# A change to a kernel

A Trainium2 kernel in Tile. Each change is traced through the code before it is run; then its result is given, and at the end why.

## The inputs

From the reference program:

~~~python
D_MODEL = 1024
BATCH = 1
SEQ = 256
DEPTH = 2
GRID_W = 64
CTX_LEN = 256
HEAD_DIM = 64
FOURIER_GROUPS = 4
FOURIER_GROUP_CH = 64
FOURIER_W = FOURIER_GROUPS * FOURIER_GROUP_CH
G_HEADS = 8
G_KV = 2
G_GROUP = G_HEADS // G_KV
W_HEADS = 4
W_KV = 2
W_GROUP = W_HEADS // W_KV
WINDOW = 128
Q_BLOCK = 128
N_BRANCH = 3
SPLIT_SIZES = (FOURIER_W,
               G_HEADS * HEAD_DIM, G_KV * HEAD_DIM, G_KV * HEAD_DIM,
               W_HEADS * HEAD_DIM, W_KV * HEAD_DIM, W_KV * HEAD_DIM,
               N_BRANCH * D_MODEL)
IN_W = sum(SPLIT_SIZES)
ROPE_THETA = 10000.0
N_EXPERTS = 16
CAPACITY_FACTOR = 2
EXPERT_FF = D_MODEL
EPS = 1e-6
NEG_INF = -1e30
MEM_LEN = 256
RMS_EPS = 1e-6
ROPE_THETA_2 = 500000.0
ROPE_FRACTION = 4
MOBA_HEADS = 6
MOBA_DIM = 64
MOBA_BLOCK = 256
MOBA_TOPK = 3
MOBA_Q_BLOCK = 64
DIFF_HEADS = 4
DIFF_QK_DIM = 32
DIFF_V_DIM = 64
SB_HEADS = 6
SB_DIM = 64
XATTN_HEADS = 4
XATTN_DIM = 128
MOBA_W = MOBA_HEADS * MOBA_DIM
SB_W = SB_HEADS * SB_DIM
def setup_inputs(seed=0):
    out = dict(first_inputs(seed))
    for name, value in second_inputs(seed + 1).items():
        if name != "x":
            out[name + "_2"] = value
    return out
def setup_inputs(seed=0):
    import zlib
    import numpy as np
    out = dict(_drawn_inputs(seed))
    spreads = {}
    factors = {'b_ada': 3.779,
     'norm1_g': 4.07,
     'q_norm_g': 8.0,
     'k_norm_g': 8.0,
     'sink': 8.0,
     'norm2_g': 2.988,
     'attn_norm_g_2': 3.559,
     'diff_lambda_q1_2': 4.236,
     'diff_lambda_k1_2': 4.689,
     'diff_head_norm_g_2': 8.0,
     'xattn_norm_g_2': 8.0,
     'mem_norm_g_2': 8.0,
     'final_norm_g_2': 2.734}
    for name, (base, spread) in spreads.items():
        noise = np.random.default_rng([zlib.crc32(name.encode()), seed]).standard_normal(out[name].shape)
        drawn = base * np.exp(spread * noise) if base else spread * noise
        out[name] = __import__('jax').numpy.asarray(drawn.astype(out[name].dtype))
    for name, factor in factors.items():
        out[name] = (out[name] * factor).astype(out[name].dtype)
    return out
~~~

## The kernel

This version passes the check below. Parts that the changes do not touch are left out, as marked.

~~~python
import heapq
import math
from contextlib import ExitStack
import numpy as np
import concourse.bacc as bacc
import concourse.bass as bass
import concourse.tile as tile
from concourse import mybir
from concourse.bass_utils import run_bass_kernel_spmd
F32 = mybir.dt.float32
F32R = mybir.dt.float32r
BF16 = mybir.dt.bfloat16
# ... lines 13 to 16 left out
D = 1024
# ... lines 18 to 32 left out
BUFS = {"W": (2048, 4), "HH": (2048, 1), "HL": (2048, 1), "OH": (2048, 1), "OL": (2048, 1), "Z0": (2048, 1), "Z1": (2048, 1),
        "QA": (2048, 1), "QB": (1024, 1), "KX": (2048, 1), "KC": (2048, 1), "G0": (2048, 1), "G1": (2048, 1), "XC": (2048, 1),
        "DFT": (2048, 1), "S4": (1024, 3), "S2": (512, 5), "wh": (512, 3), "wl": (512, 3), "gb": (1024, 1),
# ... lines 36 to 40 left out
PSUM_TAGS = ("lin", "aux", "acc")
O_LF, O_GQ, O_GK, O_GV, O_WQ, O_WK, O_WV, O_GATE = 0, 256, 768, 896, 1024, 1280, 1408, 1536
def constants():
# ... lines 44 to 55 left out
    inv = (np.float32(10000.0) ** (-np.arange(0, 32, 2, dtype=np.float32) / np.float32(32))).astype(np.float32)
# ... lines 57 to 70 left out
    i16 = (np.float32(1.0) / (np.float32(500000.0) ** (np.arange(0, 16, 2, dtype=np.float32) / np.float32(16)))).astype(np.float32)
    i8 = (np.float32(1.0) / (np.float32(500000.0) ** (np.arange(0, 8, 2, dtype=np.float32) / np.float32(8)))).astype(np.float32)
# ... lines 73 to 81 left out
def extras(f):
    def cols(a):
        return a.reshape(-1, 128).T
    def rows(*a):
        return np.broadcast_to(np.concatenate([v.reshape(-1) for v in a]), (128, sum(v.size for v in a)))
# ... lines 87 to 93 left out
def reduction_pieces():
# ... lines 95 to 98 left out
    for _ in range(8):
        p = round(rest / lsb) * lsb
        M.append(float(p))
        rest, lsb = rest - p, lsb / 128
    rest, lsb = two_pi, Fraction(2) ** -9
    for _ in range(3):
        p = round(rest / lsb) * lsb
        Q.append(float(p))
        rest, lsb = rest - p, lsb / 4096
    return M, Q
class Buffer:
    def __init__(self, make, row=0, after=None):
        self.make, self.row, self.after = make, row, after
        self.tile = None
        self.seen, self.ops = [], []
    def get(self):
        if self.tile is None:
            self.tile = self.make()
        return self.tile
class View:
    def __init__(self, buf, ap):
        self.buf, self.ap = buf, ap
        self.shape, self.dtype = tuple(ap.shape), ap.dtype
# ... lines 122 to 125 left out
    def bitcast(self, dt):
        return View(self.buf, self.ap.bitcast(dt))
    def unsqueeze(self, i):
        return View(self.buf, self.ap.unsqueeze(i))
    def to_broadcast(self, shape):
        return View(self.buf, self.ap.to_broadcast(shape))
    def resolve(self):
        t = self.buf.get()
        if t.dtype != self.dtype:
            t = t.bitcast(self.dtype)
        return bass.AP(t.tensor, self.ap.offset, self.ap.ap)
class Plan:
    UNITS = ("tensor", "scalar", "vector", "gpsimd", "sync")
    class Unit:
        def __init__(self, plan, u, eng):
            self.plan, self.u, self.eng = plan, u, eng
# ... lines 142 to 154 stand in the diff
        row = v.buf.row
        if not row:
            return 0, 128, 1
        ap = v.ap
        key = (row, ap.offset, ap.ap)
        if key not in self.masks:
# ... lines 161 to 164 left out
            while dims and dims[-1][0] <= 8 * max(run, 1):
                st, n = dims.pop()
# ... lines 167 to 173 left out
            self.masks[key] = (p0, p0 + ap.ap[0][1], bits)
        return self.masks[key]
    @staticmethod
    def cost(u, name, outs, ins, kw):
        o = outs[0]
        n = math.prod(o.shape[1:])
# ... lines 180 to 207 stand in the diff
        i = len(self.ops)
        deps = set()
        for write, group in ((False, ins), (True, outs)):
            for v in group:
                if not isinstance(v, View):
                    continue
                p0, p1, bits = self.where(v)
                keep, found = [], False
                for e in v.buf.seen:
                    j, q0, q1, m, wr = e
                    hit = (write or wr) and q0 < p1 and p0 < q1 and m & bits
                    if hit and j != i:
                        deps.add(j)
                        found = True
                        if write and p0 <= q0 and q1 <= p1 and not m & ~bits:
                            continue
                    keep.append(e)
                keep.append((i, p0, p1, bits, write))
                v.buf.seen = keep
                if not found and v.buf.after is not None:
                    deps.update(v.buf.after.ops)
                v.buf.ops.append(i)
        deps.discard(i)
        if u == 1 and name == "activation":
            f = kw.get("func", args[2] if len(args) > 2 else None)
            g = self.GROUPS.get(f)
            if g:
                cur, ops, last = self.group
                if cur is None or g == cur or (g == "x" and cur in "tl") or (cur == "x" and g in "tl"):
                    self.group[0] = g if cur in (None, "x") else cur
                else:
# ... lines 239 to 291 stand in the diff
                if est[j] < end + lat:
# ... lines 293 to 300 stand in the diff
        back = [[] for _ in range(n)]
        for j in range(n):
            for i, lat in succ[j]:
# ... lines 304 to 326 stand in the diff
        return a.resolve() if isinstance(a, View) else a
class Net:
    def __init__(self, tc, A, out, ctx, dbg=None, stop=None):
        self.tc, self.nc, self.A, self.out = tc, Plan(tc.nc), A, out
        self.dbg, self.stop = dbg or {}, stop
        self.sp = ctx.enter_context(tc.tile_pool(name="g", bufs=1))
        self.pp = ctx.enter_context(tc.tile_pool(name="pp", bufs=1, space=bass.MemoryType.PSUM))
        self.bufs, self.turn = {}, {}
# ... lines 335 to 341 stand in the diff
            return self.slot(SHARED[tag][i % len(SHARED[tag])])
        n, count = BUFS[tag]
        i = self.turn.get(tag, 0)
        self.turn[tag] = i + 1
        psum = tag in PSUM_TAGS
        key = f"{tag}{i % count}"
        old = self.bufs.get(key)
        if old is None or tag in MIXED:
            pool, name = self.pp if psum else self.sp, f"{key}_{i}"
            old = self.bufs[key] = Buffer(lambda: pool.tile([128, n], F32, name=name, tag=key), 0 if psum else n, old)
        return View(old, bass.AP(self.A["consts"].tensor, 0, [[n, 128], [1, n]]))
    def t(self, shape, dt, tag):
        n = math.prod(shape[1:])
        v = self.slot(tag)[:shape[0], :n]
        if dt != F32:
            v = v.bitcast(dt)
        if len(shape) > 2:
            k = "abcde"[:len(shape) - 1]
            v = v.rearrange("p (%s) -> p %s" % (" ".join(k), " ".join(k)), **dict(zip(k, shape[1:])))
        return v
    def persist(self, shape, dt, name):
        t = self.sp.tile(shape, dt, name=name, tag=name)
        return View(Buffer(lambda: t, math.prod(shape[1:])), t)
# ... lines 365 to 372 left out
    def dump(self, key, src, idx):
        if key in self.dbg:
            self.nc.sync.dma_start(self.dbg[key][idx], src)
# ... lines 376 to 383 left out
        return v
    def step(self, n=None):
        for _ in range(self.bgrate if n is None else n):
            if self.bg:
# ... lines 388 to 408 stand in the diff
                if kc // 4 not in slots:
# ... lines 410 to 417 stand in the diff
        ws = self.split_stream(src, blocks, K, order)
        for n0 in blocks:
            ps = [self.lin_ps() for _ in range(2)]
            for kc in order:
                wh, wl = next(ws)
                for t in range(2):
                    s = slice(t * 128, t * 128 + 128)
                    self.mm3(ps[t], hi[:, kc, s], lo[:, kc, s], wh, wl, kc == order[0], kc == order[-1])
            for t in range(2):
                evac(t, n0 - c0, ps[t])
    def linear_T(self, hi, lo, src, c0, evac, K=8):
        nc = self.nc
        ps = [self.lin_ps() for _ in range(2)]
        ws = self.split_stream(src, [c0], K, list(range(K)))
        for kc in range(K):
            wh, wl = next(ws)
            for c in range(4):
                o = ps[c // 2][:, (c % 2) * 256:(c % 2) * 256 + 256]
                cs = slice(c * 128, c * 128 + 128)
                st = kc == 0 and c % 2 == 0
                nc.tensor.matmul(o, wh[:, cs], hi[:, kc, :], start=st, stop=False, skip_group_check=True)
                nc.tensor.matmul(o, wl[:, cs], hi[:, kc, :], start=False, stop=False, skip_group_check=True)
# ... lines 440 to 452 stand in the diff
        nc.gpsimd.tensor_scalar(out=r, in0=ssq, scalar1=1.0 / width, scalar2=EPS, op0=ALU.mult, op1=ALU.add)
        nc.gpsimd.tensor_tensor(out=r, in0=r, in1=self.mhalf[:, :n], op=ALU.pow)
        return r
    def rms(self, x, out):
        nc = self.nc
        for t in range(2):
            ssq = self.small(1, "ssq")
            if out[t] is x[t]:
# ... lines 461 to 469 left out
    def to_T(self, xn, a, b, hi=None, lo=None, full=None):
        nc = self.nc
        for c2 in range(0, 8, 2):
# ... lines 473 to 477 left out
            for c in range(2):
                ch = c2 + c
                sc = a[:, ch:ch + 1]
                bi = b[:, ch:ch + 1] if b is not None else None
                if hi is not None:
                    if bi is not None:
                        nc.scalar.activation(hi[:, ch, :], v[:, c], AF.Identity, bias=bi, scale=sc)
                    else:
                        nc.scalar.activation(hi[:, ch, :], v[:, c], AF.Copy, scale=sc)
# ... lines 487 to 489 left out
                if hi is None and c == 1:
                    nc.scalar.activation(f, v[:, c], AF.Identity, bias=bi, scale=sc)
                elif bi is not None:
                    nc.vector.tensor_scalar(out=f, in0=v[:, c], scalar1=sc, scalar2=bi, op0=ALU.mult, op1=ALU.add)
                else:
                    nc.vector.tensor_scalar(out=f, in0=v[:, c], scalar1=sc, scalar2=None, op0=ALU.mult)
                if hi is not None:
                    (nc.gpsimd if c else nc.vector).tensor_tensor(out=lo[:, ch, :], in0=f, in1=hi[:, ch, :].bitcast(F32), op=ALU.subtract)
    def split_T(self, src, hi, lo, c4):
        nc = self.nc
        for t in range(2):
# ... lines 501 to 505 left out
            nc.scalar.activation(hi[:, c4:c4 + 4, s], v, AF.Copy)
            nc.vector.tensor_tensor(out=lo[:, c4:c4 + 4, s], in0=v, in1=hi[:, c4:c4 + 4, s].bitcast(F32), op=ALU.subtract)
# ... lines 508 to 512 left out
    def sub_scaled(self, out, f, hi, scale):
        nc = self.nc
        if scale == 1.0:
            nc.vector.tensor_tensor(out=out, in0=f, in1=hi.bitcast(F32), op=ALU.subtract)
        else:
            nc.vector.scalar_tensor_tensor(out=out, in0=f, scalar=scale, in1=hi.bitcast(F32), op0=ALU.mult, op1=ALU.subtract)
    def split_evac(self, hi, lo, ps, scale=1.0):
        self.nc.scalar.activation(hi, ps, AF.Copy, scale=scale)
        self.sub_scaled(lo, ps, hi, scale)
    def sml(self, name, o=0, n=None):
        a, w = SMALL[name]
        return self.small_t[:, a + o:a + o + (w if n is None else n)]
    def setup(self):
        nc, A = self.nc, self.A
# ... lines 527 to 543 left out
        nc.vector.scalar_tensor_tensor(out=ct, in0=ct, scalar=1.0, in1=cc, op0=ALU.add, op1=ALU.mult)
# ... lines 545 to 553 left out
    def setup2(self):
        nc, A = self.nc, self.A
# ... lines 556 to 581 left out
        for i in range(2):
            nc.vector.tensor_tensor(out=lq[:, 2 * i], in0=lq[:, 2 * i], in1=lq[:, 2 * i + 1], op=ALU.mult)
            nc.vector.tensor_reduce(out=dots[:, i], in_=lq[:, 2 * i], axis=AX.X, op=ALU.add)
        nc.scalar.activation(dots, dots, AF.Exp)
        for l in range(2):
            li = self.lam_init(l)
            nc.vector.tensor_tensor(out=self.nlam[:, l:l + 1], in0=dots[:, 1, l:l + 1], in1=dots[:, 0, l:l + 1], op=ALU.subtract)
            nc.vector.tensor_scalar(out=self.nlam[:, l:l + 1], in0=self.nlam[:, l:l + 1], scalar1=-li, scalar2=None, op0=ALU.add)
# ... lines 590 to 598 left out
        def sub(out, src, k, piece):
            stt(out=out, in0=k, scalar=-piece, in1=src, op0=ALU.mult, op1=ALU.add)
        ts(out=k1, in0=ang, scalar1=1.0 / (2 * math.pi * 4096), scalar2=MAGIC, op0=ALU.mult, op1=ALU.add)
        ts(out=k1, in0=k1, scalar1=-MAGIC, scalar2=None, op0=ALU.add)
# ... lines 603 to 606 left out
        ts(out=k2, in0=a3, scalar1=1.0 / (2 * math.pi), scalar2=MAGIC, op0=ALU.mult, op1=ALU.add)
        ts(out=k2, in0=k2, scalar1=-MAGIC, scalar2=None, op0=ALU.add)
# ... lines 609 to 616 left out
        nc.vector.tensor_tensor(out=r, in0=r, in1=a3, op=ALU.add)
        PI = 3.1415925
        ts(out=k1, in0=r, scalar1=math.pi / 2, scalar2=None, op0=ALU.add)
        ts(out=k2, in0=k1, scalar1=math.pi, scalar2=None, op0=ALU.is_gt)
        sub(k1, k1, k2, 2 * math.pi)
# ... lines 622 to 631 left out
    @staticmethod
    def lam_init(l):
        return 0.8 - 0.6 * math.exp(-0.3 * l)
    def ada_units(self, l, rs):
# ... lines 636 to 638 left out
        for r in rs:
            box = {}
            def unit(r=r, k=0, box=box):
                if k == 0:
                    box["ps"] = self.acc_ps()
# ... lines 644 to 650 left out
            units += [lambda unit=unit, k=k: unit(k=k) for k in range(8)]
        return units
    def ada_finish(self, l, r, ps):
        nc = self.nc
        ev = self.t([128, 512], F32, "S2")
        nc.scalar.activation(ev, ps, AF.Copy)
        pt = self.aux_ps()
        v = pt.rearrange("p (i w) -> p i w", i=4)
        for i in range(4):
            nc.tensor.transpose(v[:, i], ev[:, i * 128:i * 128 + 128], self.ident)
        mod = self.modT[l]
        bcol = self.sml("b_ada", 48 * l, 48)
        for s in range(2):
# ... lines 664 to 666 left out
            nc.vector.tensor_tensor(out=o, in0=i0, in1=b, op=ALU.add)
        for s in range(2):
            if r == 0:
                nc.vector.scalar_tensor_tensor(out=self.A1[l][:, 0, s, :], in0=mod[:, 8:16, s], scalar=1.0,
                                               in1=self.sml("norm1_g", 8 * l, 8), op0=ALU.add, op1=ALU.mult)
                nc.vector.tensor_copy(self.B1[l][:, 0, s, :], mod[:, 0:8, s])
            if r == 2:
                nc.vector.scalar_tensor_tensor(out=self.A1[l][:, 1, s, :], in0=mod[:, 32:40, s], scalar=1.0,
                                               in1=self.sml("norm2_g", 8 * l, 8), op0=ALU.add, op1=ALU.mult)
                nc.vector.tensor_copy(self.B1[l][:, 1, s, :], mod[:, 24:32, s])
    def gate_bcast(self, l, s, first, tag="gb", scale=1.0):
        nc = self.nc
        g = self.t([128, D], F32, tag)
        for h in range(2):
# ... lines 681 to 685 left out
            nc.scalar.activation(g[:, h * 512:h * 512 + 512], ps, AF.Copy, scale=scale)
# ... lines 687 to 707 left out
    def rope_apply(self, out, z, ct, st, H):
# ... lines 709 to 717 left out
        nc.vector.tensor_tensor(out=out, in0=out, in1=t2, op=ALU.add)
    def head_rstd(self, z, H, d=64):
# ... lines 720 to 723 left out
        nc.vector.tensor_reduce(out=ss, in_=sq.rearrange("p (h d) -> p h d", h=H), axis=AX.X, op=ALU.add)
        return self.rstd(ss, H, d)
    def stack_q(self, qf, H, dst, t, scale=1.0):
        nc = self.nc
        hl = self.t([128, H, 2, 64], F32R, "S4")
        nc.scalar.activation(hl[:, :, 0, :], qf, AF.Copy, scale=scale)
        self.sub_scaled(hl[:, :, 1, :], qf, hl[:, :, 0, :], scale)
        f = hl.rearrange("p h a d -> p h (a d)")
        for h0 in range(0, H, 4):
# ... lines 733 to 736 left out
            self.evac(dst[:, h0:h0 + n, t * 128:t * 128 + 128], ps[:, :n * 128].rearrange("p (h c) -> p h c", h=n))
    def stack_k(self, kf, dsts, t):
        nc = self.nc
        H = kf.shape[1]
        for hs in range(0, H, 4):
            m = min(4, H - hs)
            hl = self.t([128, m, 4, 64], F32R, "S4")
            for j in range(2):
                nc.scalar.activation(hl[:, :, j, :], kf[:, hs:hs + m], AF.Copy)
            for j in range(2):
                nc.vector.tensor_tensor(out=hl[:, :, 2 + j, :], in0=kf[:, hs:hs + m], in1=hl[:, :, j, :].bitcast(F32), op=ALU.subtract)
            f = hl.rearrange("p h a b -> p h (a b)").rearrange("p h (a c) -> p h a c", a=2)
            for h0, n, ap in dsts:
                if not hs <= h0 < hs + m:
                    continue
# ... lines 752 to 756 left out
                self.evac(ap[:, :, :, t * 128:t * 128 + 128], ps[:, :n * 256].rearrange("p (h a c) -> p h a c", h=n, a=2))
    def softmax_tile(self, ps, width, out, sink=None):
# ... lines 759 to 761 left out
        if sink is not None:
# ... lines 763 to 766 left out
        nc.scalar.activation(out, ps, AF.Exp, bias=nm, scale=1.0, accum_out=rs)
        if sink is not None:
# ... lines 769 to 771 left out
            nc.vector.tensor_tensor(out=rs2, in0=rs, in1=es, op=ALU.add)
# ... lines 773 to 776 left out
    def pipeline(self, stages, n, gap):
        last = max(lag for _, lag in stages)
# ... lines 779 to 782 left out
    def attention(self, l, qA, qB, kTs, Vs, oh, ol):
# ... lines 784 to 786 left out
        st = {}
        def kv_of(h):
            return h // 4 if h < 8 else 2 + (h - 8) // 2
        def scores(i):
            h, qt = i // 2, i % 2
            win = h >= 8
            kv = kv_of(h)
# ... lines 794 to 796 left out
            for j in range(nk):
                o = ps[:, j * 256:j * 256 + 256]
                lastm = mask and j == 1
                nc.tensor.matmul(o, q, kTs[j][:, kv, 0, :], start=j == 0, stop=False, skip_group_check=True)
                nc.tensor.matmul(o, q, kTs[j][:, kv, 1, :], start=False, stop=not lastm, skip_group_check=True)
# ... lines 802 to 812 left out
        def transposes(i):
# ... lines 814 to 816 left out
            P, PT = st.pop(i), st["PT", h]
            tp = self.aux_ps()
            for kc in range(2 * nk):
                nc.tensor.transpose(tp[:, kc * 128:kc * 128 + 128], P[:, kc * 128:kc * 128 + 128], self.ident)
            self.evac(PT[:, :, qt * 128:qt * 128 + 128], tp[:, :W].rearrange("p (k c) -> p k c", k=2 * nk))
        def values(i):
            if i % 4 != 3:
                return
            hp = i // 4
            po = self.aux_ps()
            for kc in range(2 * nk):
                for j in range(2):
                    h = 2 * hp + j
                    nc.tensor.matmul(po[64 * j:64 * j + 64, 0:256], Vs[kc // 2][:, kc % 2, kv_of(h), :], st["PT", h][:, kc, :],
                                     start=kc == 0, stop=kc == 2 * nk - 1, skip_group_check=True)
            self.split_evac(oh[:, 2 + hp, :], ol[:, 2 + hp, :], po[:, 0:256])
        self.pipeline(((scores, 0), (transposes, 2), (values, 3)), 24, 1300)
    def fourier(self, z, oh, ol):
        nc = self.nc
        ys = []
        for c in range(2):
# ... lines 838 to 841 left out
            self.evac(y, ps)
            ys.append(y)
# ... lines 844 to 848 left out
    def heads_prep(self, l, s, cols, t, kT, V, qA, qB):
# ... lines 850 to 854 left out
        if qA is not None:
# ... lines 856 to 866 left out
        if qA is None:
# ... lines 868 to 881 left out
    def context_kv(self, hi, lo, z):
        w_in = self.A["w_in"][1]
        ps = [self.lin_ps() for _ in range(2)]
        for kk in range(0, 8, 4):
            wt = self.wslot().rearrange("p (k c) -> p k c", k=4)
            for j, c0 in enumerate((O_GK, O_WK)):
# ... lines 888 to 902 stand in the diff
                return zt[:, o:o + H * 64].rearrange("p (h d) -> p h d", h=H)
            self.heads_prep(l, s, cols, t, kT, V, qA, qB)
        self.fourier(z, oh, ol)
        if s:
# ... lines 907 to 909 left out
    def dense(self, l, s, x, hi, lo, z, front=None):
        nc, A = self.nc, self.A
        w_in = A["w_in"][l]
        self.qkv(l, hi, lo, z)
        if front is not None:
# ... lines 915 to 924 left out
        def gates(todo):
            for i, (b, n) in enumerate(todo):
# ... lines 927 to 931 left out
                def ev(t, n0, ps, g=g):
                    nc.scalar.activation(g[:, t], ps, AF.Tanh, scale=0.5)
                self.linear(hi, lo, w_in, O_GATE + b * D + n * 512, 512, ev)
# ... lines 935 to 937 left out
        def branches(n):
# ... lines 939 to 943 left out
            ks = [(0, 0, wf[:, 0]), (0, 1, wf[:, 1])] + [(1, 2 + k, wg[:, k]) for k in range(4)] + [(2, 6, wf[:, 2]), (2, 7, wf[:, 3])]
            ps = None
            for i, (b, kc, w) in enumerate(ks):
                first = i == 0 or ks[i - 1][0] != b
# ... lines 948 to 954 stand in the diff
                if last:
                    for t in range(2):
                        gsl, msl = gts[b, n][:, t], m[t][:, nsl]
                        o = gsl if b else msl
                        nc.vector.scalar_tensor_tensor(out=o, in0=gsl, scalar=1.0, in1=ps[t], op0=ALU.add, op1=ALU.mult)
                        if b:
                            (nc.vector if b == 2 else nc.gpsimd).tensor_tensor(out=msl, in0=msl, in1=gsl, op=ALU.add)
# ... lines 962 to 969 left out
        def evx(t, n0, ps):
            tmp = self.t([128, 512], F32, "S2")
            nc.vector.tensor_tensor(out=tmp, in0=ps, in1=g1[:, n0:n0 + 512], op=ALU.mult)
            (nc.vector if n0 else nc.gpsimd).tensor_tensor(out=x[t][:, n0:n0 + 512], in0=x[t][:, n0:n0 + 512], in1=tmp, op=ALU.add)
        self.linear(mh, ml, A["w_out"][l], 0, 1024, evx)
    def route(self, l, s, x, xtags, htag):
# ... lines 976 to 994 left out
        ps = self.aux_ps()
# ... lines 996 to 1007 left out
        nc.vector.tensor_tensor_scan(out=pos[:, 0], data0=pos[:, 1], data1=sel, initial=0.0, op0=ALU.mult, op1=ALU.add)
        nc.vector.tensor_tensor(out=w0, in0=pos[:, 0], in1=sel, op=ALU.mult)
        ps = self.aux_ps()
# ... lines 1011 to 1013 left out
    def moe(self, l, streams, mid=None):
        nc, A = self.nc, self.A
# ... lines 1016 to 1025 left out
        def gather(g):
            xg = self.t([128, 8, 4, TK], F32, ("HH", "HL")[g % 2] if S == 2 else "S4")
            for i, (x, s, xn, aff, code, pm, pt) in enumerate(streams):
                for c4 in range(0, 8, 4):
# ... lines 1030 to 1034 left out
                    for c in range(4):
# ... lines 1036 to 1041 left out
                        else:
                            nc.vector.tensor_scalar(out=o, in0=src, scalar1=av, scalar2=bv, op0=ALU.mult, op1=ALU.add)
            return xg
        tws, g2 = [], []
        def choice_weights():
            for i, (x, s, xn, aff, code, pm, pt) in enumerate(streams):
                pst = self.aux_ps()
                pas = []
                for t in range(2):
# ... lines 1051 to 1053 left out
                    pas.append(pa.rearrange("p e c -> p (e c)"))
# ... lines 1055 to 1060 left out
                tws.append(tw)
                for t in range(2):
# ... lines 1063 to 1065 left out
                    self.evac(pt[:, :, t * 128:t * 128 + 128], pst.rearrange("p (g c) -> p g c", g=4))
                g2.append(self.gate_bcast(l, s, 40, ("gb", "QB")[i]))
        def scatter(g, Y):
            for i in reversed(range(S)):
                x, s, xn, aff, code, pm, pt = streams[i]
                twc = tws[i][:, g:g + 1]
                for n in range(2):
                    sl = slice(n * 512, n * 512 + 512)
                    yh = self.t([128, 512], F32R, "wh")
                    yl = self.t([128, 512], F32R, "wl")
                    y = Y[i][:, sl]
                    nc.vector.scalar_tensor_tensor(out=y, in0=y, scalar=twc, in1=g2[i][:, sl], op0=ALU.mult, op1=ALU.mult)
                    nc.scalar.activation(yh, y, AF.Copy)
                    nc.vector.tensor_tensor(out=yl, in0=y, in1=yh.bitcast(F32), op=ALU.subtract)
                    for t in range(2):
# ... lines 1081 to 1084 left out
                        nc.vector.tensor_tensor(out=x[t][:, sl], in0=ps, in1=x[t][:, sl], op=ALU.add)
        def mm(src, stat):
            ps = self.lin_ps()
            for kk in range(0, 8, 2):
                w = self.wload(src, kk, 2, 0, 1024)
                for k in range(2):
                    kc = kk + k
                    for j in range(NG):
                        nc.tensor.matmul(ps[j * TK:(j + 1) * TK, :CW], stat(kc), w[:, k, j * CW:(j + 1) * CW],
                                         start=kc == 0, stop=kc == 7, skip_group_check=True)
# ... lines 1095 to 1099 left out
        for g in range(4):
            xg = xgs.pop(g)
            Y = [self.t([128, D], F32, "S4") for i in range(S)] if S == 2 else [yb[:, g % 2]]
            for e4 in range(4):
# ... lines 1104 to 1115 left out
                ptr = self.aux_ps()
                for c in range(NI):
                    nc.tensor.transpose(ptr[:, c * 128:c * 128 + 128], sil[:, c * 128:c * 128 + 128], self.ident)
                hT = self.t([128, 8, TK], F32, "S2")
                self.evac(hT.rearrange("p (j c) t -> p c j t", j=NG),
                          ptr[:, :CW].rearrange("p (c j t) -> p c j t", c=NI, j=NG))
                py = mm(A["w_down_e"][l, e], lambda k: hT[:, k, :])
                for j in range(NG):
                    for i in range(S):
                        self.evac(Y[i][e4 * 32:e4 * 32 + 32, j * CW:(j + 1) * CW], py[j * TK + i * 32:j * TK + i * 32 + 32, :CW])
                if e == 8 and mid is not None:
# ... lines 1127 to 1133 left out
    def memory(self):
        nc, A = self.nc, self.A
        m = self.t([128, 2, D], F32, "G0")
        nc.sync.dma_start(m, A["mem_2"][0].rearrange("(t p) c -> p t c", p=128))
        mt = [m[:, t] for t in range(2)]
        n = self.t([128, 2, D], F32, "G1")
        mn = self.rms(mt, [n[:, t] for t in range(2)])
        for l in range(2):
            hi, lo = self.hilo(*(("HH", "HL"), ("OH", "QA"))[l])
# ... lines 1143 to 1149 stand in the diff
        xs = self.x
        self.routed = {}
        self.bg, self.bgrate = self.ada_units(0, (0,)), 2
        self.memory()
        self.flush()
# ... lines 1155 to 1160 left out
        hi, lo = self.hilo("HH", "HL")
# ... lines 1162 to 1164 left out
        hi, lo = self.hilo("HH", "HL")
# ... lines 1166 to 1173 left out
        kc = self.t([128, 2, D], F32, "KC")
        xnc = self.rms(self.xc, [kc[:, t] for t in range(2)])
# ... lines 1176 to 1187 left out
        hi, lo = self.hilo("HH", "HL")
# ... lines 1189 to 1212 left out
    def final_norm(self, x, gain, dst=None):
# ... lines 1214 to 1216 left out
        for t in range(2):
# ... lines 1218 to 1221 left out
            o = x[t] if dst is None else junk
            nc.vector.scalar_tensor_tensor(out=o, in0=x[t], scalar=r, in1=g, op0=ALU.mult, op1=ALU.mult)
            if dst is not None:
# ... lines 1225 to 1227 left out
    def silu(self, g):
        nc = self.nc
        e = self.t([128, 384], F32, "S2")[:, :g.shape[1]]
        nc.scalar.activation(e, g, AF.Tanh, scale=0.5)
        nc.vector.scalar_tensor_tensor(out=g, in0=e, scalar=1.0, in1=g, op0=ALU.add, op1=ALU.mult)
    def partial_rope(self, z, cs, t, H, w):
# ... lines 1234 to 1241 left out
        nc.vector.tensor_tensor(out=z[:, :, 0:w], in0=t1, in1=t2, op=ALU.add)
    def causal_P(self, ps, first=None):
# ... lines 1244 to 1255 left out
        ps = self.aux_ps()
# ... lines 1257 to 1264 left out
    def causal_T(self, P):
# ... lines 1266 to 1270 left out
        self.evac(PT, tp[:, :384])
# ... lines 1272 to 1286 left out
    def gated_out(self, h, po, z, mg, o0):
        if h not in (3, 5):
            return
        a, b = (0, 4) if h == 3 else (4, 6)
        for t in range(2):
# ... lines 1292 to 1298 stand in the diff
        for t in range(2):
            v = z[t][:, 0:768].rearrange("p (h d) -> p h d", h=12)
            self.partial_rope(v, self.cs16, t, 12, 16)
            self.stack_q(v[:, 0:6], 6, qT, t, 0.125)
            self.stack_k(v[:, 6:12], kd, t)
        for t in range(2):
            self.silu(z[t][:, 1152:1536])
        st = {}
# ... lines 1307 to 1313 left out
            st[h] = self.causal_T(st[h])
        def values(h):
            if h % 4 == 0:
                st["po"] = self.po_ps()
            self.pv3(st.pop(h), lambda kc: z[kc][:, 768 + h * 64:832 + h * 64], st["po"], h % 4 * 64)
# ... lines 1319 to 1325 stand in the diff
        kT = self.t([128, 8, 256], F32R, "OL")
        sc = 32 ** -0.5
        for t in range(2):
            v = z[t][:, 0:512].rearrange("p (h d) -> p h d", h=16)
            self.partial_rope(v, self.cs8, t, 16, 8)
            for isk, dst in ((0, qT), (1, kT)):
# ... lines 1332 to 1334 left out
                for j in range(2):
                    a = j if isk else 2 * j
                    b = 2 + j if isk else 2 * j + 1
                    nc.scalar.activation(hl[:, :, a, :], src, AF.Copy, scale=s_)
                    self.sub_scaled(hl[:, :, b, :], src, hl[:, :, a, :], s_)
                f = hl.rearrange("p h a d -> p h (a d)")
                for h0 in range(0, 8, 4):
# ... lines 1342 to 1344 left out
                    self.evac(dst[:, h0:h0 + 4, t * 128:t * 128 + 128], ps.rearrange("p (h c) -> p h c", h=4))
# ... lines 1346 to 1350 left out
        st = {}
        def scores(i):
# ... lines 1353 to 1357 left out
            (P1, r1), (P2, r2) = st.pop(i - 1), st.pop(i)
            r2n = self.small(2, "r2n")
            nc.vector.tensor_scalar(out=r2n, in0=r2, scalar1=nl, scalar2=None, op0=ALU.mult)
            for qt, sl in ((0, slice(0, 128)), (1, slice(128, 384))):
                nc.gpsimd.tensor_scalar(out=P1[:, sl], in0=P1[:, sl], scalar1=r1[:, qt:qt + 1], scalar2=0.0, op0=ALU.mult, op1=ALU.add)
                nc.vector.scalar_tensor_tensor(out=P1[:, sl], in0=P2[:, sl], scalar=r2n[:, qt:qt + 1], in1=P1[:, sl], op0=ALU.mult, op1=ALU.add)
# ... lines 1364 to 1367 left out
        def values(i):
            if i == 1:
                st["po"] = self.po_ps()
            if i % 2:
                h = i // 2
                self.pv3(st["P", h], lambda kc: z[kc][:, 512 + h * 64:576 + h * 64], st["po"], h * 64)
        self.pipeline(((scores, 0), (transposes, 2), (values, 3)), 8, 1300)
        po = st["po"]
        for t in range(2):
            o = po[:, t]
            r = self.head_rstd(o, 4)
            g = z[t][:, 768:1024].rearrange("p (h d) -> p h d", h=4)
# ... lines 1380 to 1386 stand in the diff
        for t in range(2):
            v = z[t][:, 0:768].rearrange("p (h d) -> p h d", h=12)
            self.stack_q(v[:, 0:6], 6, qT, t, 0.125)
            self.stack_k(v[:, 6:12], kd, t)
        for t in range(2):
# ... lines 1392 to 1394 left out
        st = {}
        def scores(h):
# ... lines 1397 to 1407 left out
            nc.vector.scalar_tensor_tensor(out=lb, in0=zz, scalar=0.0, in1=e, op0=ALU.min, op1=ALU.subtract)
            nc.vector.tensor_tensor(out=e, in0=lb, in1=zz, op=ALU.subtract)
# ... lines 1410 to 1412 left out
            nc.scalar.activation(L[:, 0], e, AF.Copy)
            nc.vector.tensor_tensor(out=L[:, 1], in0=e, in1=L[:, 0].bitcast(F32), op=ALU.subtract)
            st[h] = lb, L
        def sums(h):
# ... lines 1417 to 1423 left out
            nc.vector.tensor_tensor(out=lb, in0=pb[:, 0:384], in1=lb, op=ALU.add)
# ... lines 1425 to 1427 left out
        def values(h):
            if h % 4 == 0:
                st["po"] = self.po_ps()
            self.pv3(st.pop(h)[0], lambda kc: z[kc][:, 768 + h * 64:832 + h * 64], st["po"], h % 4 * 64)
            self.gated_out(h, st["po"], z, mg, 640)
        self.pipeline(((scores, 0), (sums, 1), (values, 2)), 6, 2600)
    def add_evac(self, t, n0, ps):
        sl = slice(n0, n0 + 512)
        self.nc.vector.tensor_tensor(out=self.x[t][:, sl], in0=ps, in1=self.x[t][:, sl], op=ALU.add)
    def xattn(self, l):
        nc, A = self.nc, self.A
        hi, lo = self.hilo("HH", "HL")
        self.norm2(self.sml("xattn_norm_g_2", 8 * l, 8), hi, lo)
        kx, vx = self.kv[l]
# ... lines 1442 to 1444 left out
        st = {}
# ... lines 1446 to 1461 left out
        def transposes(h):
# ... lines 1463 to 1465 left out
            for qt in range(2):
                for kc in range(2):
                    nc.tensor.transpose(tv[:, kc, qt], P[:, qt, kc * 128:kc * 128 + 128], self.ident)
            PT = self.t([128, 2, 256], F32, "S4")
            self.evac(PT.rearrange("p k c -> p (k c)"), tp)
            st[h] = PT
        def values(h):
            PT = st.pop(h)
            po = self.aux_ps()
            for kc in range(2):
                nc.tensor.matmul(po[:, 0:256], vx[:, kc, h * 128:h * 128 + 128], PT[:, kc, :], start=kc == 0, stop=kc == 1)
            self.split_evac(ox[:, 0, h, :], ox[:, 1, h, :], po[:, 0:256])
        self.pipeline(((scores, 0), (transposes, 1), (values, 2)), 4, 1300)
        self.linear(ox[:, 0], ox[:, 1], A["w_xo_2"][l], 0, 1024, self.add_evac, K=4)
    def second(self):
        nc, A = self.nc, self.A
        self.kv = {}
        self.final_norm(self.x, A["final_g"])
        for l in range(2):
# ... lines 1485 to 1487 left out
            nc.sync.dma_start(kf.rearrange("p h c -> p (h c)"), A["kv"][l][:, 0:1024])
            nc.sync.dma_start(vx.rearrange("p a c -> p (a c)"), A["kv"][l][:, 1024:2048])
            nc.scalar.activation(kx[:, 0], kf, AF.Copy)
            nc.vector.tensor_tensor(out=kx[:, 1], in0=kf, in1=kx[:, 0].bitcast(F32), op=ALU.subtract)
            self.kv[l] = (kx, vx)
            hi, lo = self.hilo("HH", "HL")
            self.norm2(self.sml("attn_norm_g_2", 8 * l, 8), hi, lo)
            w_in = A["w_in_2"][l]
# ... lines 1496 to 1498 left out
            self.stick_in(hi, lo, w_in, zs)
            zd = [self.t([128, 1024], F32, "G%d" % t) for t in range(2)]
            self.diff_in(hi, lo, w_in, zd)
            self.stick(zs, mg)
            zm = self.z_tiles(1536)
            self.moba_in(hi, lo, w_in, zm)
# ... lines 1505 to 1509 left out
            self.linear(mh, ml, A["w_out_2"][l], 0, 1024, self.add_evac, order=[4, 5, 6, 7, 0, 1, 2, 3])
# ... lines 1511 to 1516 left out
def build(nc, A, out, dbg=None, stop=None):
    with ExitStack() as ctx:
        tc = ctx.enter_context(tile.TileContext(nc))
        net = Net(tc, A, out, ctx, dbg, stop)
        kv = nc.dram_tensor("kv", (2, 128, 2048), F32, kind="Internal").ap()
        A["kv"] = View(Buffer(lambda: kv), kv)
# ... lines 1523 to 1529 left out
def kernel(**inputs):
    nc = bacc.Bacc("TRN2", target_bir_lowering=False, num_devices=1)
    feed = {k: np.asarray(v) for k, v in inputs.items()}
    feed.update(extras(feed))
    A = {k: nc.dram_tensor(k, v.shape, mybir.dt.from_np(v.dtype), kind="ExternalInput").ap() for k, v in feed.items()}
# ... lines 1535 to 1539 left out
~~~

## The check

Each version is built for the chip and then run in the instruction-level simulator with its race detector on. The run must end, and the outputs must be finite and agree with the reference within bounds. A version can fail by a data race, a semaphore race, a deadlock, NaN or inf, wrong values, a read of memory that it has not written, or a refusal by the build. The simulator fills memory that was never written with NaN and refuses most reads of bytes that still belong to an earlier tile. Tile gives a tile its slot at its first write; tiles of one tag take their slots in the order in which the code first writes them, while other ready work may be reordered; a deadlock over slots is found when the kernel is built. The race detector takes semaphore waits and drains, with what follows from them, as order. Queue order serves between TensorE's matmuls and transposes, except in the row-tile case below; on another engine it does not order a compute instruction's write after an earlier compute instruction's read, whatever the distance. It also counts as data races, when nothing orders them, two engines on one PSUM bank and 32-partition quadrant, reads included; two matmuls from different row tiles of one tiling mode into one bank and quadrant; and two Pool instructions in which different Q7 cores both read or both write the same 16 partitions, the cores being counted from each operand's start partition. A wait on an engine's compute instruction covers its earlier compute instructions. Most reads of SBUF or PSUM bytes last written under another tensor's name are refused, padding included.

## Change 1, to the kernel above

~~~diff
--- before.py
+++ after.py
@@ -142,13 +142,13 @@
         def __getattr__(self, name):
             fn = getattr(self.eng, name)
             def call(*args, **kw):
-                self.plan.add(self.u, name, fn, args, kw)
+                self.plan.add([(self.u, name, fn, args, kw)])
             return call
     def __init__(self, nc):
         self.bass = nc
         for u, name in enumerate(self.UNITS):
             setattr(self, name, Plan.Unit(self, u, getattr(nc, name)))
-        self.ops, self.unit, self.dur, self.lat, self.pred = [], [], [], [], []
+        self.ops, self.alts, self.lat, self.pred = [], [], [], []
         self.masks = {}
         self.group = [None, [], []]
     def where(self, v):
@@ -180,28 +180,28 @@
         psum = any(isinstance(a, View) and not a.buf.row for a in ins + outs)
         if u == 0:
             if name == "transpose":
-                return 2 * math.prod(ins[0].shape[:1]) / 2.4, 150
+                return 2 * ins[0].shape[0] / 2.4
             mov = ins[1]
             t = (4 if mov.dtype == F32 else 1) * math.prod(mov.shape[1:]) / 2.4
-            if mov.dtype == F32 and o.shape[0] <= 64:
-                t /= 128 // o.shape[0]
-            return t, 150
+            return t * o.shape[0] / 128 if mov.dtype == F32 and o.shape[0] <= 64 else t
         if u == 1:
-            ptr = sum(1 for a in ins[1:]) + len(outs) - 1
-            return (52 if psum else 93) + 0.833 * n + 93 * ptr, 130
+            return (52 if psum else 93) + 0.833 * n + 93 * (len(ins) + len(outs) - 2)
         if u == 2:
             n = max([n] + [math.prod(a.shape[1:]) for a in ins])
             if name == "reciprocal":
-                return 75 + 6.3 * (n - 1), 130
+                return 75 + 6.3 * (n - 1)
             fast = name in ("tensor_scalar", "tensor_copy", "memset") and not psum
-            return 65 + (0.52 if fast else 1.04) * n + 60 * sum(1 for a in ins[1:] if tuple(a.shape[1:]) == (1,)), 130
+            return 65 + (0.52 if fast else 1.04) * n + 60 * sum(1 for a in ins[1:] if tuple(a.shape[1:]) == (1,))
         if u == 3:
             if kw.get("op") == ALU.pow:
-                return 390 + 77 * n, 130
-            return 140 + (2.13 if name == "tensor_tensor" else 4 if name == "tensor_copy" else 1.0) * n, 130
-        return max(60.0, math.prod(o.shape) / 89.4), 2000
+                return 390 + 77 * n
+            return 140 + (2.13 if name == "tensor_tensor" else 4 if name == "tensor_copy" else 1.0) * n
+        return max(60.0, math.prod(o.shape) / 89.4)
     GROUPS = {AF.Tanh: "t", AF.Ln: "l", AF.Silu: "s", AF.Sin: "n", AF.Exp: "x"}
-    def add(self, u, name, fn, args, kw):
+    def either(self, *calls):
+        self.add([(self.UNITS.index(u), name, getattr(getattr(self.bass, u), name), args, kw) for u, name, args, kw in calls])
+    def add(self, calls):
+        u, name, fn, args, kw = calls[0]
         aps = [(k, a) for k, a in [(i, a) for i, a in enumerate(args)] + list(kw.items()) if isinstance(a, (View, bass.AP))]
         outs = [a for k, a in aps if k in ("out", "accum_out") or (k == 0 and "out" not in kw)]
         ins = [a for k, a in aps if not any(a is o for o in outs)]
@@ -239,53 +239,60 @@
                     self.group = [g, [], ops]
                 self.group[1].append(i)
                 deps.update(self.group[2])
-        d, lat = self.cost(u, name, outs, ins, kw)
-        self.ops.append((fn, args, kw))
-        self.unit.append(u)
-        self.dur.append(d)
-        self.lat.append(lat)
+        self.alts.append({c[0]: self.cost(c[0], c[1], outs, ins, c[4]) for c in calls})
+        self.ops.append({c[0]: c[2:] for c in calls})
+        self.lat.append(2000 if u == 4 else 150 if u == 0 else 130)
         self.pred.append(sorted(deps))
     def graph(self):
         n = len(self.ops)
         succ = [[] for _ in range(n)]
         for i in range(n):
             for j in self.pred[i]:
-                w = 0 if self.unit[i] == self.unit[j] == 0 else self.lat[j]
-                succ[j].append((i, w + (1300 if self.unit[i] == 4 else 0)))
+                w = 0 if 0 in self.alts[i] and 0 in self.alts[j] else self.lat[j]
+                succ[j].append((i, w + (1300 if 4 in self.alts[i] else 0)))
         return succ
-    def run_list(self, succ, prio):
-        n = len(self.ops)
+    @staticmethod
+    def run_list(succ, alts, prio):
+        n = len(alts)
         need = [0] * n
         for js in succ:
             for j, _ in js:
                 need[j] += 1
         est = [0.0] * n
         start = [0.0] * n
+        unit = [-1] * n
         free = [0.0] * 5
         avail = [[] for _ in range(5)]
         wait = [[] for _ in range(5)]
+        push, pop = heapq.heappush, heapq.heappop
         for i in range(n):
             if need[i] == 0:
-                heapq.heappush(wait[self.unit[i]], (0.0, i))
+                for u in alts[i]:
+                    push(wait[u], (0.0, i))
         left = n
         while left:
             bt, bu = None, -1
             for u in range(5):
-                if avail[u]:
-                    t = free[u]
-                elif wait[u]:
-                    t = max(free[u], wait[u][0][0])
-                else:
-                    continue
-                if bt is None or t < bt:
+                a, w = avail[u], wait[u]
+                while a and unit[a[0][1]] >= 0:
+                    pop(a)
+                while w and unit[w[0][1]] >= 0:
+                    pop(w)
+                t = free[u] if a else max(free[u], w[0][0]) if w else None
+                if t is not None and (bt is None or t < bt):
                     bt, bu = t, u
             w, a = wait[bu], avail[bu]
             while w and w[0][0] <= bt:
-                i = heapq.heappop(w)[1]
-                heapq.heappush(a, (prio[i], i))
-            i = heapq.heappop(a)[1]
-            start[i] = bt
-            end = bt + self.dur[i]
+                i = pop(w)[1]
+                if unit[i] < 0:
+                    push(a, (prio[i], i))
+            i = pop(a)[1]
+            al = alts[i]
+            end = bt + al[bu]
+            if len(al) > 1 and any(v != bu and max(free[v], bt) + d < end for v, d in al.items()):
+                free[bu] = bt
+                continue
+            start[i], unit[i] = bt, bu
             free[bu] = end
             left -= 1
             for j, lat in succ[i]:
@@ -293,8 +300,9 @@
                     est[j] = end + lat
                 need[j] -= 1
                 if need[j] == 0:
-                    heapq.heappush(wait[self.unit[j]], (est[j], j))
-        return start
+                    for u in alts[j]:
+                        push(wait[u], (est[j], j))
+        return start, unit
     def order(self, rounds=8):
         n = len(self.ops)
         succ = self.graph()
@@ -304,23 +312,25 @@
                 back[i].append((j, lat))
         prio = [0.0] * n
         for i in range(n - 1, -1, -1):
-            prio[i] = -self.dur[i] + min((prio[j] - lat for j, lat in succ[i]), default=0.0)
+            prio[i] = -min(self.alts[i].values()) + min((prio[j] - lat for j, lat in succ[i]), default=0.0)
         best = None
         for r in range(rounds):
-            st = self.run_list(succ, prio)
-            end = max(s + d for s, d in zip(st, self.dur))
+            st, un = self.run_list(succ, self.alts, prio)
+            fixed = [{u: a[u]} for a, u in zip(self.alts, un)]
+            fin = [s + f[u] for s, f, u in zip(st, fixed, un)]
+            end = max(fin)
             if best is None or end < best[0]:
-                best = (end, st)
-            self.log(r, end)
-            bk = self.run_list(back, [-(s + d) for s, d in zip(st, self.dur)])
-            prio = [-(s + d) for s, d in zip(bk, self.dur)]
-        return sorted(range(n), key=lambda i: (best[1][i], i)), best
-    def log(self, r, end):
-        pass
+                best = (end, st, un)
+            if self.trace:
+                print("schedule", r, end)
+            bk, _ = self.run_list(back, fixed, [-e for e in fin])
+            prio = [-(s + f[u]) for s, f, u in zip(bk, fixed, un)]
+        return sorted(range(n), key=lambda i: (best[1][i], i)), best[2]
+    trace = False
     def issue(self):
-        order, _ = self.order()
+        order, unit = self.order()
         for i in order:
-            fn, args, kw = self.ops[i]
+            fn, args, kw = self.ops[i][unit[i]]
             fn(*(self.real(a) for a in args), **{k: self.real(a) for k, a in kw.items()})
     @staticmethod
     def real(a):
@@ -335,7 +345,6 @@
         self.wring = ["W"]
         self.wseq = 0
         self.bg, self.bgrate = [], 0
-        self.ev = 0
     def slot(self, tag):
         if tag in SHARED:
             i = self.turn[tag] = self.turn.get(tag, -1) + 1
@@ -388,21 +397,20 @@
                 self.bg.pop(0)()
     def flush(self):
         self.step(len(self.bg))
-    def wsplit(self, w, i):
-        nc = self.nc
+    def wsplit(self, w):
         wh = self.t([128, 512], F32R, "wh")
         wl = self.t([128, 512], F32R, "wl")
-        nc.scalar.activation(wh, w, AF.Copy)
-        eng = nc.gpsimd if i % 4 == 0 else nc.vector
-        eng.tensor_tensor(out=wl, in0=w, in1=wh.bitcast(F32), op=ALU.subtract)
+        self.copy(wh, w)
+        self.nc.vector.tensor_tensor(out=wl, in0=w, in1=wh.bitcast(F32), op=ALU.subtract)
         return wh, wl
+    def copy(self, out, x):
+        self.nc.either(("scalar", "activation", (out, x, AF.Copy), {}), ("vector", "tensor_copy", (out, x), {}))
     def mm3(self, o, xh, xl, wh, wl, first, last):
         nc = self.nc
         nc.tensor.matmul(o, xh, wh, start=first, stop=False)
         nc.tensor.matmul(o, xh, wl, start=False, stop=False)
         nc.tensor.matmul(o, xl, wh, start=False, stop=last)
     def split_stream(self, src, blocks, K, order):
-        i = 0
         for c0 in blocks:
             slots = {}
             for kc in order:
@@ -410,8 +418,7 @@
                     k0 = kc // 4 * 4
                     slots[kc // 4] = self.wload(src, k0, min(4, K - k0), c0, 512)
                     self.step()
-                i += 1
-                yield self.wsplit(slots[kc // 4][:, kc % 4], i)
+                yield self.wsplit(slots[kc // 4][:, kc % 4])
     def linear(self, hi, lo, src, c0, ncols, evac, K=8, order=None):
         order = order or list(range(K))
         blocks = list(range(c0, c0 + ncols, 512))
@@ -440,13 +447,8 @@
                 nc.tensor.matmul(o, wh[:, cs], lo[:, kc, :], start=False, stop=kc == K - 1, skip_group_check=True)
         for c in range(4):
             evac(c, ps[c // 2][:, (c % 2) * 256:(c % 2) * 256 + 256])
-    def evac(self, out, ps, i=None):
-        nc = self.nc
-        self.ev += 1
-        if (self.ev if i is None else i) % 2 == 0:
-            nc.scalar.activation(out, ps, AF.Copy)
-        else:
-            nc.vector.tensor_copy(out, ps)
+    def evac(self, out, ps):
+        self.copy(out, ps)
     def rstd(self, ssq, n, width):
         nc = self.nc
         r = self.small(n, "rstd")
@@ -888,15 +890,15 @@
                 self.nc.sync.dma_start(wt[:, :, j * 256:j * 256 + 256],
                                        w_in[kk * 128:kk * 128 + 512, c0:c0 + 256].rearrange("(k p) c -> p k c", p=128))
             for k in range(4):
-                wh, wl = self.wsplit(wt[:, k], k)
+                wh, wl = self.wsplit(wt[:, k])
                 kc = kk + k
                 for t in range(2):
                     s = slice(t * 128, t * 128 + 128)
                     self.mm3(ps[t], hi[:, kc, s], lo[:, kc, s], wh, wl, kc == 0, kc == 7)
         for t in range(2):
-            self.evac(z[t], ps[t], t)
+            self.evac(z[t], ps[t])
     def qkv(self, l, hi, lo, z):
-        return self.linear(hi, lo, self.A["w_in"][l], 0, 1536, lambda t, n0, ps: self.evac(z[t][:, n0:n0 + 512], ps, t))
+        return self.linear(hi, lo, self.A["w_in"][l], 0, 1536, lambda t, n0, ps: self.evac(z[t][:, n0:n0 + 512], ps))
     def prep_and_attend(self, l, s, z, kT, V, qA, qB, oh, ol):
         for t in range(2):
             def cols(o, H, zt=z[t]):
@@ -948,7 +950,7 @@
                 last = i == 7 or ks[i + 1][0] != b
                 if first:
                     ps = [self.lin_ps() for _ in range(2)]
-                wh, wl = self.wsplit(w, i)
+                wh, wl = self.wsplit(w)
                 for t in range(2):
                     sl = slice(t * 128, t * 128 + 128)
                     self.mm3(ps[t], oh[:, kc, sl], ol[:, kc, sl], wh, wl, first, last)
@@ -1143,7 +1145,7 @@
             self.to_T(mn, self.sml("mem_norm_g_2", 8 * l, 8), None, hi, lo)
             kv = self.t([128, 2048], F32, ("KC", "KX")[l])
             self.linear_T(hi, lo, A["w_xkv_2"][l], 0, lambda c, ps: self.evac(kv[:, c * 256:c * 256 + 256], ps))
-            self.linear(hi, lo, A["w_xkv_2"][l], 512, 512, lambda t, n0, ps: self.evac(kv[:, 1024 + t * 512:1536 + t * 512], ps, t))
+            self.linear(hi, lo, A["w_xkv_2"][l], 512, 512, lambda t, n0, ps: self.evac(kv[:, 1024 + t * 512:1536 + t * 512], ps))
             nc.sync.dma_start(A["kv"][l], kv)
     def first(self):
         nc, A = self.nc, self.A
@@ -1292,7 +1294,7 @@
             self.nc.vector.scalar_tensor_tensor(out=mg[t][:, o0 + a * 64:o0 + b * 64], in0=po[:, t, :(b - a) * 64], scalar=0.5,
                                                 in1=z[t][:, 1152 + a * 64:1152 + b * 64], op0=ALU.mult, op1=ALU.mult)
     def moba_in(self, hi, lo, w_in, z):
-        return self.linear(hi, lo, w_in, 0, 1536, lambda t, n0, ps: self.evac(z[t][:, n0:n0 + 512], ps, t))
+        return self.linear(hi, lo, w_in, 0, 1536, lambda t, n0, ps: self.evac(z[t][:, n0:n0 + 512], ps))
     def moba(self, z, mg):
         nc = self.nc
         qT, kT, kd = self.six_heads()
@@ -1319,7 +1321,7 @@
             self.gated_out(h, st["po"], z, mg, 0)
         self.pipeline(((scores, 0), (transposes, 2), (values, 3)), 6, 1300)
     def diff_in(self, hi, lo, w_in, z):
-        return self.linear(hi, lo, w_in, 1536, 1024, lambda t, n0, ps: self.evac(z[t][:, n0:n0 + 512], ps, t))
+        return self.linear(hi, lo, w_in, 1536, 1024, lambda t, n0, ps: self.evac(z[t][:, n0:n0 + 512], ps))
     def diff(self, l, z, mg):
         nc = self.nc
         qT = self.t([128, 8, 256], F32R, "OH")
@@ -1380,7 +1382,7 @@
             nc.gpsimd.tensor_tensor(out=g, in0=g, in1=r.unsqueeze(2).to_broadcast([128, 4, 64]), op=ALU.mult)
             nc.vector.tensor_tensor(out=mg[t][:, 384:640], in0=o, in1=z[t][:, 768:1024], op=ALU.mult)
     def stick_in(self, hi, lo, w_in, z):
-        return self.linear(hi, lo, w_in, 2560, 1536, lambda t, n0, ps: self.evac(z[t][:, n0:n0 + 512], ps, t))
+        return self.linear(hi, lo, w_in, 2560, 1536, lambda t, n0, ps: self.evac(z[t][:, n0:n0 + 512], ps))
     def stick(self, z, mg):
         nc = self.nc
         qT, kT, kd = self.six_heads()
~~~

### Trace

1. The hunks in order.
- `Unit.call` wraps its call in a one-element list. `Plan.__init__` replaces `unit` and `dur` with `alts`.
- `cost` returns one number, with latency moved to `add`. `either` is new, and `add` takes a list of calls.
- `graph` and `run_list` handle operations with several possible engines. `order` returns start order and chosen units, and `issue` picks the matching call.
- `self.ev` goes. `wsplit` loses its index and GpSimd choice, `copy` is new, and `evac` becomes `copy`.
- Callers in `split_stream`, `context_kv`, `qkv`, `dense`, `memory`, `moba_in`, `diff_in` and `stick_in` drop an argument.
- No pool tag, shape, slot count, matmul flag or DMA changes.

2. Tuple positions. `either` builds `(self.UNITS.index(u), name, getattr(getattr(self.bass, u), name), args, kw)`, that is (1, "activation", fn, (out, x, AF.Copy), {}) and (2, "tensor_copy", fn, (out, x), {}). `c[0]` is the unit, `c[1]` the name, `c[4]` is kw, and `c[2:]` is (fn, args, kw). `issue` unpacks `self.ops[i][unit[i]]` into those three. Positions agree. `self.nc` in `Net` is a `Plan`, so `self.nc.either` is the method and not a `Unit`.

3. Do the dependencies fit both alternatives? `add` uses `calls[0]`. Position 0 is `out`, position 1 the input; `AF.Copy` is neither a View nor an AP. `outs = [out]`, `ins = [x]`, identical for `tensor_copy`. The group test sees `AF.Copy`, which is absent from `GROUPS`, so `if g:` skips it. Access records therefore hold whichever engine is chosen.

4. `cost`. For unit 1 the old pointer count was (len(ins) − 1) + (len(outs) − 1), now `len(ins) + len(outs) - 2`: equal, 0 for a copy. For unit 0, with 64 rows, t/(128//64) equals t·64/128. Every branch returns a positive scalar. The latencies 150, 130 and 2000 reappear in `self.lat.append`.

5. `run_list`, first trip. A ready copy is pushed to `wait[1]` and `wait[2]`. Each selection strips heads with `unit >= 0`. If `avail[u]` is non-empty after stripping, its head is unassigned; entries moved from `wait` are pushed only when `unit[i] < 0`. So `pop(a)` yields an unassigned item. If `a` is empty, `bt` is at least `w[0][0]`, so the inner loop moves at least that head.

6. Can an operation be lost by `continue`? The declining unit pops it and never pushes it back. Take a 512-wide SBUF copy: ScalarE 93 + 0.833·512 ≈ 519.5, VectorE 65 + 0.52·512 ≈ 331. Unit 1 at bt = 1000 with free[2] = 1050 compares 1381 with 1519.5 and declines; the item stays in unit 2's heap. If unit 2 declined too, the loop would end with `bu = -1` and an empty pop.
Declining on unit 1 requires max(free[2], bt) + d2 < bt + d1, hence d2 < d1. Declining on unit 2 requires d1 < d2 by the same line. Durations are fixed, so only one side can ever decline. From PSUM at 512: ScalarE 478.5, VectorE 597.5; only VectorE can decline. No item disappears, and every iteration removes a heap entry, so the loop ends.

7. Middle and last trips. When unit 2 takes the item, `unit[i] = 2`; the stale copy in `wait[1]` or `avail[1]` is stripped when it reaches the head. `need[j]` falls once per edge, because successors run only after an actual assignment. A declined unit gets `free[bu] = bt`, so time does not go backward. At the end every `unit` is nonnegative and `a[u]` in `fixed` exists. The backward pass has single alternatives, whose test `len(al) > 1` is false.

8. Does `sorted(... (start, i))` keep dependencies? A successor's `est` is at least the predecessor's end plus a nonnegative latency, and all durations are positive, so its start is strictly later. Issue order respects every edge, including `after.ops`, which keeps a MIXED slot's new first write behind all operations of the old tile. Program order of `add` calls is unchanged, so slot order is too; no new cycle over slots arises here.

9. Legality. `wsplit` may now issue VectorE `tensor_copy(wh, w)`, FP32 in SBUF to F32R in SBUF. `evac` already sent every second copy to `nc.vector.tensor_copy`, among them `stack_q` into `dst`, and `diff` passes an F32R `kT` through the same kind of evacuation. All `copy` sources are SBUF or PSUM and destinations SBUF; ScalarE and VectorE may both read PSUM per the Trainium skill's PSUM page.

10. Values. Could VectorE leave `wh` unrounded, making `wl` zero and costing precision? The evacuated transposes come from already split values, so they do not prove rounding. The Trainium skill's VectorE page has FP32 compute inside, with conversion to the output dtype implied; VectorE already writes F32R residuals such as `lo` and `wl`. `wl = w - wh` is computed from the stored `wh`, so the split is consistent whatever the rounding direction. F32R copy rounding is not stated outright; this remains a small doubt.

11. Same-engine reuse in `wsplit`. Three `wh` slots: trip 0 writes wh0, VectorE subtracts reading wh0, PE reads wh0 and wl0; trip 3 may write wh0 from VectorE. Is that write ordered after the old VectorE read? The old matmul with wl0 needed the subtract complete, and the new write must wait for the matmuls that read wh0. That chain orders it by semaphores, not by queue order. The copy followed by the subtract is a read-after-write on VectorE that needs a wait; Tile generates it from the tracked access.

12. PSUM evacuation. A bank read by either engine is one tracked access in Tile, and the next accumulation's first matmul depends on it through `seen`, with `where` returning the whole bank for row 0. The engine choice is fixed before Tile sees the instruction, so its semaphores go to the right engine.

13. Removed names. The printed callers of `evac` and `wsplit` all match the new signatures; `log`, `dur`, `unit` and `self.ev` have no printed user left. Left-out lines cannot be examined on this point.

14. Weighing. The scheduler loses no operation, order follows dependencies, and the new engine choice carries the same accesses. The riskiest new access is the VectorE write of `wh`; `wl` taken from the stored `wh`, and the matmul reads ahead of slot reuse, close it. The remaining doubt is F32R rounding in that copy. The forecast is a pass.

Verdict before the run: it passes the check (chance of passing: 87 in 100).

### Result

The version passed the check.

## Why change 1 passed

A near version read memory that it had not written, or went out of bounds:

~~~text
RuntimeError: Attempt to read data for sbuf tensor W3_3_186 (id: 50) accessed memory that's uninitialized
~~~

From that version to this one:

~~~diff
--- before.py
+++ after.py
@@ -291,4 +291,5 @@
             end = bt + al[bu]
             if len(al) > 1 and any(v != bu and max(free[v], bt) + d < end for v, d in al.items()):
+                free[bu] = bt
                 continue
             start[i], unit[i] = bt, bu
~~~

The easiest place to break is the decline in `run_list`. Before it, `while w and w[0][0] <= bt` may have moved several operations into `avail`. From then on `t = free[u] if a else ...` takes the unit's free time and no longer looks at their `est`. If ScalarE, idle since 0, wakes at `bt` = 5000, moves two 512-wide SBUF copies whose `est` is 5000 and declines one because VectorE is free at 5050, a stale `free` lets the other start at 0 (invented numbers, not run). `order` sorts by start and `issue` follows that order, so the copy would go out ahead of the load that fills its tile, and Tile takes its dependencies from the order in which it is given the instructions. `free[bu] = bt` keeps every operation left in `avail` at or after its `est`; with nonnegative latencies and positive durations, each successor then starts after its predecessor.

The near version differs by that one line and stopped at `W3_3_186` as "uninitialized". The name fits `f"{key}_{i}"` for the first use of weight slot W3, so likely the first reader, such as the `copy` in `wsplit`, was issued before the weight load; the message does not name the reader. The rule comes from the code; the message shows its breach. The old loop had no decline: it always ran what it popped and set `free[bu] = end`.

The trace in hindsight. Steps 7 and 8 decided it: "`free[bu] = bt`, so time does not go backward", then "Issue order respects every edge". The reason is right but thin: it never says that operations already in `avail` lose their `est`, which is what the line protects. Step 14 named the VectorE write of `wh` as riskiest; the near run points to the decline instead. Step 6's figures recount correctly: 519.5, 331, 1381, 478.5, 597.5. The pass settles in the simulator the doubts on F32R copies in step 10 and on unseen callers in step 13, which rested on left-out lines; it says nothing of F32R rounding on the chip.

To carry over. In a list scheduler whose order becomes the issue order, when a unit may refuse a popped operation, check that its clock still advances to the time at which the other operations were judged ready. Otherwise one of them can be placed before its producer.
